# A change to a kernel

A Trainium2 kernel in raw Bass. Each change is traced through the code before it is run; then its result is given, and at the end why.

## The inputs

From the reference program:

~~~python
D_MODEL = 1024
BATCH = 1
SEQ = 256
DEPTH = 2
HEAD_DIM = 64
N_FOX = 6
N_DSA = 5
N_SB = 5
N_IDX_HEADS = 8
IDX_DIM = 64
TOPK_MAX = 256
N_MEM = 256
N_CA_HEADS = 4
CA_HEAD_DIM = 128
D_FF = 2816
ROPE_THETA = 10000.0
Q_BLOCK = 128
NORM_EPS = 1e-6
N_BRANCH = 3
HALF_STEP = 0.5
FGATE_BIAS_OFFSET = 3.0
FOX_W = N_FOX * HEAD_DIM
DSA_W = N_DSA * HEAD_DIM
SB_W = N_SB * HEAD_DIM
CA_W = N_CA_HEADS * CA_HEAD_DIM
IN_SPLITS = (3 * FOX_W, N_FOX, 3 * DSA_W, N_IDX_HEADS * IDX_DIM, IDX_DIM, N_IDX_HEADS, 3 * SB_W, N_BRANCH * D_MODEL)
D_IN = 3 * FOX_W + N_FOX + 3 * DSA_W + N_IDX_HEADS * IDX_DIM + IDX_DIM + N_IDX_HEADS + 3 * SB_W + N_BRANCH * D_MODEL
MIX_WIDTH = D_MODEL
SSD_HEADS = 8
SSD_HEAD_DIM = 64
SSD_INNER = SSD_HEADS * SSD_HEAD_DIM
SSD_GROUPS = 2
SSD_STATE = 128
SSD_CONV = 4
SSD_CHUNK = 256
SSD_XBC = SSD_INNER + 2 * SSD_GROUPS * SSD_STATE
SC_HEADS = 4
SC_HEAD_DIM = 64
SC_WIDTH = SC_HEADS * SC_HEAD_DIM
SC_CONV = 3
NSA_HEADS = 4
NSA_HEAD_DIM = 64
def setup_inputs(seed=0):
    out = dict(first_inputs(seed))
    for name, value in second_inputs(seed + 1).items():
        if name != "x":
            out[name + "_2"] = value
    return out
def setup_inputs(seed=0):
    import zlib
    import numpy as np
    out = dict(_drawn_inputs(seed))
    spreads = {}
    factors = {'ca_norm': 6.855,
     'mem_norm': 6.093,
     'ssd_d_2': 5.052,
     'ssd_norm_w_2': 3.205,
     'cmp_k_pos_2': 64.0,
     'cmp_v_pos_2': 28.475,
     'ffn_norm_w_2': 3.147,
     'ffn_conv_b_2': 3.199,
     'final_norm_w_2': 8.691,
     'ffn2_norm': 3.374}
    for name, (base, spread) in spreads.items():
        noise = np.random.default_rng([zlib.crc32(name.encode()), seed]).standard_normal(out[name].shape)
        drawn = base * np.exp(spread * noise) if base else spread * noise
        out[name] = jnp.asarray(drawn.astype(out[name].dtype))
    for name, factor in factors.items():
        out[name] = (out[name] * factor).astype(out[name].dtype)
    return out
~~~

## The kernel

This version passes the check below. Parts that the changes do not touch are left out, as marked.

~~~python
import numpy as np
import concourse.bass as bass
from concourse import mybir
import itertools
from contextlib import ExitStack
F32 = mybir.dt.float32
I32 = mybir.dt.int32
ALU = mybir.AluOpType
ACT = mybir.ActivationFunctionType
AX = mybir.AxisListType
P = 128
D = 1024
S = 256
T = S // P
C = D // P
# ... lines 16 to 28 left out
TRI = S + P
# ... lines 30 to 39 left out
SSD_H, SSD_W = 8, 512
# ... lines 41 to 97 left out
class Banks:
# ... lines 99 to 132 left out
    def released(self, name="dve_released"):
        return self.n.value(name) + sum(r == name for _, r in self.queue)
def build(nc, io, out, plan, found):
# ... lines 136 to 138 left out
    with ctx:
# ... lines 140 to 144 left out
        xg = sb("xg", [P, C, S])
        hT = sb("hT", [P, C, S])
        memN = sb("memN", [P, C, S])
# ... lines 148 to 152 left out
        arena = sb("arena", [P, 11100])
# ... lines 154 to 216 left out
        xbc, scm = ca(8, S), ca(6, S)
# ... lines 218 to 224 left out
        pair_aside = [ca(3, P) for _ in range(3)]
        g3 = gates[:, :, :].rearrange("p a b -> p (a b)")
        cg = Carve(g3)
        mT, cbT, xdt, zE = cg(SSD_H, TRI), cg(2, TRI), cg(T, SSD_W), cg(4, S)
# ... lines 229 to 240 left out
        gate_places = {name: v_.rearrange("p (k two) s -> p k (two s)", two=2)
# ... lines 242 to 249 stand in the diff
        cg = Carve(g3)
# ... lines 251 to 267 left out
        sem = {name: ctx.enter_context(nc.semaphore(name)) for name in (
            [f"weights_in{r}" for r in range(RING)]
            + ["ident_in", "ones_in", "consts_in"] + [f"x_in{k}" for k in range(4)] + [f"first_in{k}" for k in range(3)] + [
# ... lines 271 to 292 left out
               "sums_made", "pair_read", "pair_staged", "product_done", "snapped", "t_ready", "tg_ready", "turn_done", "turn_kept",
               "halves_turned", "turned_used", "keys_turned", "keys_doubled", "kv_doubled",
# ... lines 295 to 301 stand in the diff
               "mem_squared", "mem_rstd_done", "mem_scaled", "mem_ready", "memg_ready", "memt_ready", "weighed",
               "softplus_in", "softplus_out",
# ... lines 304 to 328 left out
        GATE_PLACES = ("gates", "xg", "gates", "scores", "xg")
# ... lines 330 to 334 left out
        VALUES1 = [(O_SV, V_S), (O_DV, V_D)]
        TOK1_A = [[(O_FV + 256, P + N_FOX, V_F + 256), (O_IW, N_IDX, V_IW)],
# ... lines 337 to 344 stand in the diff
        TOK2 = [(Z_DT, 8, 0), (Z_VS, HD, 8), (Z_VW, HD, 8 + HD), (Z_NG, 12, 8 + 2 * HD)]
        EARLY = 4
# ... lines 347 to 367 left out
        def tile_parts(tiles):
            parts = []
            for j, (_, _, cols) in enumerate(tiles):
                a = j * P
                for o, w in cols:
                    parts.append((a, o, w))
                    a += w
            return parts
        def tok_parts(cols):
            parts, a = [], 0
            for o, w, _ in cols:
# ... lines 379 to 391 left out
        sum_slots, gate_slots, pair_slots, first_slots, fox_slots = [], [], [], [], []
# ... lines 393 to 406 left out
        class Loader:
# ... lines 408 to 416 left out
            def cols(self, w, l, parts, used_by):
                r = self.slot(used_by)
                v = ring[r][:, :].rearrange("p (c n) -> p c n", n=S)
                for a, o, width in parts:
                    self.sp.dma_start(v[:, :, a:a + width], w[l, :, o:o + width].rearrange("(c p) n -> p c n", p=P))\
                        .then_inc(sem[f"weights_in{r}"], 16)
# ... lines 423 to 439 left out
            def ffn_s(self, w_gu, w_down, l, between=None, early=EARLY_S):
                for f in range(1 if between else 0, N_F):
                    self.cols(w_gu, l, [(0, f * P, P), (P, f * P + D_FF, P)],
# ... lines 443 to 446 left out
            def ffn2_s(self, w_gu, w_down, l):
                for p in LOADS2:
                    f = ORDER2[p]
                    w = min(P, D_FF2 - f * P)
                    self.cols(w_gu, l, [(0, f * P, w), (w, f * P + D_FF2, w)],
# ... lines 452 to 473 left out
        def _(sp):
            n = Counts()
            ld = Loader(sp, n)
# ... lines 477 to 485 left out
            ld.first()
            first_quarter(sp, 3, (1,))
            sp.dma_start(consts[:, P:3 * P], io["consts"][:, P:3 * P]).then_inc(sem["ones_in"], 16)
            for l in range(DEPTH):
                ld.ffn_s(io["ffn1_w_gu"], io["ffn1_w_down"], l, None if l else tables, EARLY_S if l else EARLY_FIRST)
                for tiles in pairs(FIRST1):
                    ld.cols(io["w_in"], l, tile_parts(tiles), ("proj_done", len(tiles)))
                for tiles in PAIRS1:
                    ld.cols(io["w_in"], l, tile_parts(tiles), ("product_done", 7))
                for o, _ in VALUES1:
                    ld.cols(io["w_in"], l, [(0, o, S)], ("product_done", 7))
                for cols in TOK1_A:
                    ld.cols(io["w_in"], l, tok_parts(cols), ("proj_done", T))
                for tiles in GATES_A:
                    ld.cols(io["w_in"], l, tile_parts(tiles), ("first_paired", 1))
                ld.cols(io["w_in"], l, [(0, O_FV, S)], ("fox_paired", 1))
                for tiles in GATES_C:
                    ld.cols(io["w_in"], l, tile_parts(tiles), ("gate_done", len(tiles)))
                for tiles in GATE_PAIRS:
                    ld.cols(io["w_in"], l, tile_parts(tiles), ("gate_paired", 1))
                for tiles in GATES_D:
                    ld.cols(io["w_in"], l, tile_parts(tiles), ("gate_done", len(tiles)))
                for m in range(0, C, 2):
                    r = ld.slot(("proj_done", 6))
# ... lines 510 to 519 left out
                for q in range(4):
                    ld.cols(io["w_out"], l, [(0, 2 * P * q, 2 * P)], ("product_done", 7))
                for w in ("ca_w_kv", "ca_w_q"):
                    for j in range(2):
                        ld.cols(io[w], l, [(0, 2 * P * j, 2 * P)], ("product_done", 7))
                for j in range(2):
                    ld.cols(io["ca_w_kv"], l, [(0, CA_W + 2 * P * j, 2 * P)], ("product_done", 7))
                ld.down(io["ca_w_o"], l, CA_W)
                ld.ffn_s(io["ffn2_w_gu"], io["ffn2_w_down"], l)
# ... lines 529 to 536 stand in the diff
                    v = ring[r][:, :].rearrange("p (j n) -> p j n", n=P)
                    for k, w in enumerate(("cmp_k_w1_2", "cmp_v_w1_2")):
# ... lines 539 to 541 left out
                for tiles in SLOTS2C:
                    ld.cols(io["w_in_2"], l, tile_parts(tiles), ("proj_done", len(tiles)))
                for tiles in SLOTS2Z:
                    ld.cols(io["w_in_2"], l, tile_parts(tiles), ("pair_done", 1))
                ld.down(io["w_out_2"], l, D, OUT2)
                ld.ffn2_s(io["ffn_w_up_2"], io["ffn_w_down_2"], l)
# ... lines 548 to 570 left out
        def _(pe):
            n = Counts()
            banks = Banks(n, where)
            slots = Slots(n)
            def free(kind, releaser="dve_released"):
                last = banks.oldest()
                if last:
                    pe.wait_ge(sem[last[0]], last[1])
                return bank[banks.take(kind, releaser)]
# ... lines 580 to 597 left out
            def norm_step(tile):
                two = two_norms[0]
                sums_at, factors_at = (0.5 if late[0] else 0), (1.5 if two else 1)
                if x_turned[0]:
                    sums_at, factors_at = 1, 1.5
                if tile == sums_at:
# ... lines 604 to 607 left out
                    for src, a in ((hT, 0), (a4, T)) if two else ((hT, 0),):
# ... lines 609 to 615 left out
                elif tile == factors_at:
                    if two:
# ... lines 618 to 621 left out
                    for src, a in ((rstd, 0), (rstd2, S)) if two else ((rstd, 0),):
# ... lines 623 to 676 left out
            def proj1():
                for i, tiles in enumerate(pairs(FIRST1)):
# ... lines 679 to 681 left out
                    for j in range(len(tiles)):
                        k = 2 * i + j
                        b = free("proj_done")
                        up(b, view, j * P, P, xg, first=(k == 0), tile=k).then_inc(sem["proj_done"], 1)
# ... lines 686 to 700 left out
                        pe.wait_ge(sem["dve_released"], first_read)
# ... lines 702 to 824 left out
            def first_tiles(view, loaded):
                two = [free("up_done") for _ in range(2)]
# ... lines 827 to 961 left out
            def ffn2_s():
                gu0, gate0, snap0 = n.value("gu_ready"), n.value("gate_ready"), n.value("snapped")
                for p, f in enumerate(ORDER2[:EARLY2]):
# ... lines 965 to 970 left out
                    for half in range(2 if f < 21 else 1):
                        b = free("up_done")
                        up(b, view, half * P, P, xg, first=(p == 0 and half == 0)).then_inc(sem["up_done"], 1)
                        norm_step(2 * p + half)
                pe.wait_ge(sem["t_ready"], n("t_ready"))
                for q in range(len(ORDER2) - EARLY2):
# ... lines 977 to 987 left out
                    if q == 1:
                        pe.wait_ge(sem["dve_released"], banks.released())
# ... lines 990 to 1061 left out
                            last[i].then_inc(sem["attn_done"], 1)
# ... lines 1063 to 1080 left out
                pe.matmul(b[:, S + 8:S + 16], incl, lf[:, 1, :], start=False, stop=True).then_inc(sem["attn_done"], 1)
# ... lines 1082 to 1084 left out
            def attention1():
# ... lines 1086 to 1103 left out
                      .then_inc(sem["attn_done"], 1)
# ... lines 1105 to 1112 left out
                        .then_inc(sem["attn_done"], 1)
# ... lines 1114 to 1140 left out
                        .then_inc(sem["attn_done"], 1)
# ... lines 1142 to 1159 left out
                        .then_inc(sem["attn_done"], 1)
                outputs_kept = banks.released()
                banks.first((6, 7, 5))
                for m in range(C):
# ... lines 1164 to 1173 left out
                        pe.wait_ge(sem["dve_released"], outputs_kept)
                    two = [free("proj_done") for _ in range(2)]
# ... lines 1176 to 1196 left out
                        pe.wait_ge(sem["dve_released"], branches_read)
# ... lines 1198 to 1220 left out
            def memory():
# ... lines 1222 to 1262 left out
                        mm.then_inc(sem["attn_done"], 1)
# ... lines 1264 to 1285 left out
                kept = banks.released("act_released") - CA_H
# ... lines 1287 to 1294 left out
                    mm.then_inc(sem["attn_done"], 1)
                weighed = banks.released() - CA_H
                down(coT, CA_H, lambda k: (sem["dve_released"], weighed + k + 1))
            def mixer2():
                def tiles_of(slots_, kind="proj_done", releaser="dve_released", between=None):
                    for tiles in slots_:
                        view, loaded = slots.next(len(tile_parts(tiles)))
                        view = view.rearrange("p (c n) -> p c n", n=S)
                        pe.wait_ge(*loaded)
                        for j, (name, i, _) in enumerate(tiles):
# ... lines 1305 to 1307 left out
                            if name == "kv":
                                h_known()
                                banks.widen()
                            b = free(kind, releaser)
                            up(b, view, j * P, P, xg if early else hT, first=(name == "sc" and i == 0),
# ... lines 1313 to 1322 left out
                                mm.then_inc(sem["attn_done"], 1)
# ... lines 1324 to 1332 left out
                def pair_of(k):
                    b11, b12, b21, b22 = hT[:, 0:4, 0:P], hT[:, 0:4, P:S], hT[:, 4:8, 0:P], hT[:, 4:8, P:S]
                    t1, t2, t3, t4 = (Th[:, i, :, :] for i in range(4))
                    slots.next(2)
                    pair_slots.append((slots.r, slots.loaded))
                    a11, a12, a21, a22 = blocks_up(slots.r)
                    s1, s2, s3, s4 = sums_of(0, P, 4, [pair_places[k]])
                    x_, y_ = (free("pair", "act_released") for _ in range(2))
                    if k == 0:
                        pe.wait_ge(sem["pair_turned"], n("pair_turned"))
                    pe.wait_ge(sem["pair_sums"], n("pair_sums"))
                    for out_, a, b_ in ((x_[:, 0:P], a12, b21), (x_[:, P:S], s2, t2), (x_[:, S:S + P], a22, t4),
                                        (x_[:, S + P:2 * S], s1, t1), (y_[:, 0:P], a11, b11), (y_[:, P:S], s3, t3),
                                        (y_[:, S:S + P], s4, b22)):
                        for c in range(4):
# ... lines 1348 to 1356 stand in the diff
                    for kT in (ksT, kwT):
                        pair_heads(lambda b, j, h: pe.matmul(
# ... lines 1359 to 1385 left out
                          start=True, stop=True).then_inc(sem["attn_done"], 1)
                keys_kept = banks.released()
# ... lines 1388 to 1390 left out
                        spread_row(b[:, 0:S], h, 32 * (h % 4), 32, S, True, True).then_inc(sem["attn_done"], 1)
                spread_sums(range(4))
                tiles_of(SLOTS2C[2:3], between=lambda: spread_sums(range(4, SSD_H)))
                pe.wait_ge(sem["dve_released"], keys_kept)
                b = free("attn_done")
                for t in range(T):
                    for i in range(2):
                        a = (2 * t + i) * 32
# ... lines 1399 to 1405 stand in the diff
                    for i in range(4):
                        mm = pe.transpose(b[:, i * P:(i + 1) * P], xbc[:, i, t * P:(t + 1) * P], ident)
                    mm.then_inc(sem["attn_done"], 1)
                pe.wait_ge(sem["sigmoid_out"], n("sigmoid_out"))
                for g in range(2):
                    b = free("attn_done")
# ... lines 1412 to 1418 stand in the diff
                    b = free("attn_done")
                    weigh_pair(b, [causal_parts([xdt[:, t, HD * h:HD * (h + 1)] for t in range(T)], mT[:, h, :])
                                   for h in (2 * i, 2 * i + 1)]).then_inc(sem["attn_done"], 1)
# ... lines 1422 to 1433 left out
                pe.wait_ge(sem["act_released"], banks.released("act_released"))
# ... lines 1435 to 1440 left out
                        .then_inc(sem["attn_done"], 1)
                pe.wait_ge(sem["operand_ready"], n("operand_ready"))
                b = free("attn_done")
                for t in range(T):
                    mm = pe.matmul(b[:, t:t + 1], zE[:, 0, t * P:(t + 1) * P], ones[:, 0:1], start=True, stop=True)
                mm.then_inc(sem["attn_done"], 1)
# ... lines 1447 to 1452 left out
                mm.then_inc(sem["attn_done"], 1)
# ... lines 1454 to 1473 left out
            pe.transpose(b[:, 0:16], rows1[0:16, :], ident[0:16, 0:16]).then_inc(sem["attn_done"], 1)
# ... lines 1475 to 1491 left out
            def turn_back(half, t):
                b = free("attn_done")
                for j in range(4):
                    c = 4 * (j // 2) + 2 * half + j % 2
                    mm = pe.transpose(b[:, j * P:(j + 1) * P], xg[:, c, t * P:(t + 1) * P], ident)
                mm.then_inc(sem["attn_done"], 1)
# ... lines 1498 to 1522 left out
        def _(act):
# ... lines 1524 to 1526 left out
            def norm(order=range(4), two=False, gained=None):
                for k in order:
                    act.wait_ge(sem["x_ready"], n("x_ready"))
                    if k == 3 and gained:
                        act.activation(xg[:, 6, :], xT[:, 6, :], ACT.Copy, scale=gained(6))
                        act.activation(xg[:, 7, :], xT[:, 7, :], ACT.Copy, scale=gained(7)).then_inc(sem["xg_ready"], 1)
# ... lines 1533 to 1573 left out
            def pair_copied(k):
                act.wait_ge(sem["pair_done"], n("pair_done"))
                x_, y_ = (seen("act", "pair") for _ in range(2))
                act.activation(pair_kept[k].rearrange("p a b -> p (a b)"), x_[:, :], ACT.Copy)\
                   .then_inc(sem["act_released"], 1)
                act.activation(pair_aside[k].rearrange("p a b -> p (a b)"), y_[:, 0:3 * P], ACT.Copy)\
                   .then_inc(sem["act_released"], 1)
                act.drain().then_inc(sem["pair_copied"], 1)
# ... lines 1582 to 1778 left out
            def loads2(l, part):
# ... lines 1780 to 1804 left out
                else:
# ... lines 1806 to 1808 left out
                    dv = io["ssd_d_2"][l].rearrange("(i two) -> two i", two=2)
# ... lines 1810 to 1818 left out
            for l in range(DEPTH):
# ... lines 1820 to 1851 left out
                    act.wait_ge(sem["attn_done"], n("attn_done"))
# ... lines 1853 to 1866 left out
                for c in range(C):
                    ins = act.activation(memG[:, c, :], memN[:, c, :], ACT.Copy, scale=gain("mem", l, c))
# ... lines 1869 to 1890 left out
                norm((2, 0, 3, 1), two=(l == DEPTH - 1),
                     gained=(lambda c: gain("ffn1", l + 1, c)) if l + 1 < DEPTH else None)
            for l in range(DEPTH):
                turn_halves(itertools.chain(*SLOTS2A), ROPED2, xr2)
# ... lines 1895 to 1897 left out
                for k in range(2):
                    src = kvT[HD * k:HD * k + HD, 0, :]
# ... lines 1900 to 1910 stand in the diff
                act.drain().then_inc(sem["cmp_kept"], 1)
                sigmoids((hidE[:, :, :], 2.0 * float(np.sqrt(2.0 / np.pi))))
                for a, b in ((0, 6), (6, 8)):
                    act.wait_ge(sem["sigmoid_in"], n("sigmoid_in"))
                    act.activation(xbc[:, a:b, :], xbc[:, a:b, :], ACT.Silu).then_inc(sem["sigmoid_out"], 1)
                    if a == 0:
# ... lines 1917 to 1926 stand in the diff
                turned([pcT], range(1), S)
# ... lines 1928 to 1930 left out
            tiles = where["attn_done"]
            act.wait_ge(sem["rstd_done"], 2 + 7 * DEPTH)
            for half in range(2):
                act.wait_ge(sem["attn_done"], len(tiles) - 2 + 2 * half)
# ... lines 1935 to 1940 left out
        def _(pool):
# ... lines 1942 to 2015 left out
            def fox_sums(l):
                sums_at("xg", *fox_slots[l]).then_inc(sem["fox_sums"], 1)
# ... lines 2018 to 2029 left out
            def pair_added(i, aside):
# ... lines 2031 to 2039 left out
            def gate_adds(q):
                kept_ = "gate_kept_v" if q == len(GATE_PAIRS) - 1 else "gate_kept"
                pool.wait_ge(sem[kept_], n(kept_))
                pair_added(12 + 2 * q, q % 2)
# ... lines 2044 to 2046 left out
            def first_adds():
                pool.wait_ge(sem["first_kept"], n("first_kept"))
                pair_added(9, 0)
# ... lines 2050 to 2096 left out
            def ffn2_s(l):
                gu0, snap0 = n.value("gu_ready"), n.value("snapped")
                def taps(p):
                    d = ups[:, p % 4, :]
                    pool.wait_ge(sem["up_tapped"], n("up_tapped"))
                    pool.tensor_tensor(d[:, 1:S], d[:, 1:S], up_parts[:, 1, 0:S - 1], ALU.add)
                    pool.drain()
                    pool.wait_ge(sem["up_tapped"], n("up_tapped"))
                    pool.tensor_tensor(d[:, 2:S], d[:, 2:S], up_parts[:, 0, 0:S - 2], ALU.add)                        .then_inc(sem["up_convolved"], 1)
                pool.memset(guT[0:HD, N_F - 1, :], 0.0)
                for p in range(EARLY2 - 1):
                    taps(p)
                due = [(max(ORDER2.index(2 * j), ORDER2.index(2 * j + 1)), j) for j in range(N_J)]
                for p in range(EARLY2, len(ORDER2)):
# ... lines 2111 to 2120 left out
                    taps(p)
# ... lines 2122 to 2126 left out
            def pair_turned():
# ... lines 2128 to 2132 left out
                pool.drain()
                pool.tensor_tensor(t2, b22, t1, ALU.subtract)
# ... lines 2135 to 2146 stand in the diff
                pool.tensor_tensor(s1, a21, a22, ALU.add)
                pool.tensor_tensor(s3, a11, a21, ALU.subtract)
                pool.drain()
                pool.tensor_tensor(s2, s1, a11, ALU.subtract)
                pool.drain()
                pool.tensor_tensor(s4, a12, s2, ALU.subtract).then_inc(sem["pair_sums"], 1)
            def pair_adds(k):
                g = pair_kept[k].rearrange("p a (b s) -> p (a b) s", s=P)
                p1, p7, p3 = (pair_aside[k][:, i, :] for i in range(3))
                pool.wait_ge(sem["pair_copied"], n("pair_copied"))
                pool.tensor_tensor(p3, p3, g[:, 3, :], ALU.add)
                pool.tensor_tensor(g[:, 0:2, :], g[:, 0:2, :], p1.unsqueeze(1).to_broadcast([P, 2, P]), ALU.add)
                pool.drain()
                pool.tensor_tensor(p7, p7, g[:, 1, :], ALU.add)
                pool.drain()
                pool.tensor_tensor(g[:, 2:4, :], g[:, 2:4, :], p7.unsqueeze(1).to_broadcast([P, 2, P]), ALU.add)
                pool.tensor_tensor(g[:, 1, :], g[:, 1, :], p3, ALU.add)
                pool.drain().then_inc(sem["pair_added"], 1)
            for l in range(DEPTH):
                if l:
# ... lines 2167 to 2177 stand in the diff
            power(rstd[:, :], ms[:, :], 2)
        @block.vector
        def _(v):
            n = Counts()
            def ts(out_, in_, s1, s2, op0, op1=None):
                if op1 is None:
                    return v.tensor_scalar(out_, in_, s1, None, op0=op0)
                return v.tensor_scalar(out_, in_, s1, s2, op0=op0, op1=op1)
            def tt(out_, a, b, op):
                return v.tensor_tensor(out_, a, b, op)
            def stt(out_, in0, s, in1, op0, op1):
                return v.scalar_tensor_tensor(out_, in0, s, in1, op0=op0, op1=op1)
# ... lines 2190 to 2198 left out
            def turn_x(step, cs):
                b11, b12, b21, b22 = xg[:, 0:4, 0:P], xg[:, 0:4, P:S], xg[:, 4:8, 0:P], xg[:, 4:8, P:S]
# ... lines 2201 to 2213 left out
            def boundary(kind, gained, scale=1.0, turn=False):
                for k in range(4):
# ... lines 2216 to 2218 left out
                    if kind == "turned":
                        ts(xg[:, 2 * k, :], b[:, 0, :], gained(2 * k), None, ALU.mult)
                        ts(xg[:, 2 * k + 1, :], b[:, 1, :], gained(2 * k + 1), None, ALU.mult)\
# ... lines 2222 to 2228 left out
                    stt(xs, b, scale, xs, ALU.mult, ALU.add).then_inc(sem["x_ready"], 1)
                    v.drain()
                    ts(xg[:, 2 * k, :], xT[:, 2 * k, :], gained(2 * k), None, ALU.mult)
                    ts(xg[:, 2 * k + 1, :], xT[:, 2 * k + 1, :], gained(2 * k + 1), None, ALU.mult)\
# ... lines 2233 to 2244 left out
            def two_factors():
# ... lines 2246 to 2251 left out
                ts(ms[:, :], rstd2[:, :], 1.0 / D, EPS, ALU.mult, ALU.add).then_inc(sem["ms_done"], 1)
# ... lines 2253 to 2258 left out
            def row_means():
                v.wait_ge(sem["mean_summed"], n("mean_summed"))
                ts(ms[:, :], bank[4][:, 0:T], 1.0 / D, EPS, ALU.mult, ALU.add).then_inc(sem["ms_done"], 1)
# ... lines 2262 to 2278 left out
            def rope_angles(part):
# ... lines 2280 to 2297 left out
                else:
                    ts(ang, ang, 3.1415925, -3.1415925, ALU.min, ALU.max).then_inc(sem["sin_in"], 1)
                v.drain()
            ROPE_AT = {8: 0, 9: 1, 12: 2, 13: 3, 18: 4, 19: 5, 20: 6}
            def mem_work(f):
                if f == 8:
                    v.wait_ge(sem["mem_squared"], n("mem_squared", T))
                    ts(mem_ms[:, :], mem_ss[:, :], 1.0 / D, EPS, ALU.mult, ALU.add).then_inc(sem["ms_done"], 1)
# ... lines 2306 to 2367 left out
                        .then_inc(sem["dve_released"], 1)
# ... lines 2369 to 2371 left out
                        .then_inc(sem["dve_released"], 1)
# ... lines 2373 to 2434 left out
            def boundary_s(kind, gained, scale, rope=False, last_products=None, turn=False):
# ... lines 2436 to 2445 left out
                def half(p):
# ... lines 2447 to 2467 left out
                    stt(x22, p5, scale, x22, ALU.mult, ALU.add).then_inc(sem["x_ready"], 1)
# ... lines 2469 to 2472 left out
                    stt(x11, p2, scale, x11, ALU.mult, ALU.add).then_inc(sem["x_ready"], 1)
# ... lines 2474 to 2517 left out
            def ffn2_s(l):
# ... lines 2519 to 2521 left out
                        .then_inc(sem["dve_released"], 1)
# ... lines 2523 to 2526 left out
                            .then_inc(sem["dve_released"], 1)
                        v.drain().then_inc(sem["up_raw"], 1)
                def conv(p):
                    d, src, c = e4[:, p % 4, :], a4[:, p % 4, :], 66 + ORDER2[p]
                    v.wait_ge(sem["gate_tapped"], n("gate_tapped"))
                    stt(d[:, 1:S], src[:, 0:S - 1], col(l, c + 44), d[:, 1:S], ALU.mult, ALU.add)
                    v.drain()
                    stt(d[:, 2:S], src[:, 0:S - 2], col(l, c), d[:, 2:S], ALU.mult, ALU.add).then_inc(sem["conv_done"], 1)
# ... lines 2535 to 2582 left out
                    ins.then_inc(sem["dve_released"], 1)
# ... lines 2584 to 2589 left out
            def proj1():
# ... lines 2591 to 2595 left out
                        ALU.mult, ALU.mult).then_inc(sem["dve_released"], 1)
# ... lines 2597 to 2607 left out
                for q, tiles in enumerate(PAIRS1):
# ... lines 2609 to 2632 left out
                    ts(d1[:, 0:P], ra, s1, None, ALU.mult).then_inc(sem["pair_read"], 1)
# ... lines 2634 to 2653 left out
                tt(hi, p45, p7.unsqueeze(1).to_broadcast([P, T, P]), ALU.add).then_inc(sem["dve_released"], 1)
# ... lines 2655 to 2665 left out
                        ins.then_inc(sem["dve_released"], 1)
# ... lines 2667 to 2673 left out
                 .then_inc(sem["dve_released"], 1)
                v.tensor_copy(gate_aside[q % 2], y_[:, 0:3 * P]).then_inc(sem["dve_released"], 1)
                v.drain().then_inc(sem["gate_kept_v"], 1)
            def less_max(p, t, heads, w):
# ... lines 2678 to 2680 left out
                ts(m, m, -1.0, None, ALU.mult).then_inc(sem["exp_in"], 1)
# ... lines 2682 to 2688 left out
                    v.wait_ge(sem["attn_done"], n("attn_done"))
# ... lines 2690 to 2692 left out
                    v.tensor_copy(d[p0:p1, :], b[p0:p1, 0:S]).then_inc(sem["dve_released"], 1)
# ... lines 2694 to 2701 left out
                 .then_inc(sem["dve_released"], 1)
# ... lines 2703 to 2709 left out
                    v.wait_ge(sem["attn_done"], n("attn_done"))
# ... lines 2711 to 2737 left out
                    v.wait_ge(sem["attn_done"], n("attn_done"))
                    tt(zS[:, h, :], seen("dve", "attn_done")[:, 0:TRI], lbS[:, h, :], ALU.add)\
                        .then_inc(sem["dve_released"], 1)
                v.drain().then_inc(sem["exp_in"], 1)
                v.wait_ge(sem["attn_done"], n("attn_done"))
# ... lines 2743 to 2749 left out
                        v.wait_ge(sem["attn_done"], n("attn_done"))
# ... lines 2751 to 2754 left out
                        ins.then_inc(sem["dve_released"], 1)
# ... lines 2756 to 2760 left out
                        v.wait_ge(sem["attn_done"], n("attn_done"))
# ... lines 2762 to 2764 left out
                            .then_inc(sem["dve_released"], 1)
# ... lines 2766 to 2798 left out
                        v.wait_ge(sem["attn_done"], n("attn_done"))
# ... lines 2800 to 2803 left out
                            .then_inc(sem["dve_released"], 1)
# ... lines 2805 to 2825 left out
                            .then_inc(sem["dve_released"], 1)
# ... lines 2827 to 2845 left out
            def out1(gained):
                for q in range(4):
# ... lines 2848 to 2864 left out
                    ts(xg[:, 2 * q, :], xT[:, 2 * q, :], gained(2 * q), None, ALU.mult)
# ... lines 2866 to 2868 left out
                    ts(xg[:, 2 * q + 1, :], xT[:, 2 * q + 1, :], gained(2 * q + 1), None, ALU.mult)\
# ... lines 2870 to 2877 left out
            def memory():
# ... lines 2879 to 2902 left out
                for i in range(2):
                    for t in range(T):
                        v.wait_ge(sem["attn_done"], n("attn_done"))
                        ts(csc[:, t, 2 * i:2 * i + 2, :], seen("dve", "attn_done")[:, :].rearrange("p (h k) -> p h k", h=2),
                           P ** -0.5, None, ALU.mult).then_inc(sem["dve_released"], 1)
# ... lines 2908 to 2934 left out
                    make_sums()
# ... lines 2936 to 2949 stand in the diff
                        v.wait_ge(sem["halves_turned"], n("halves_turned"))
# ... lines 2951 to 2960 left out
                    ins.then_inc(sem["dve_released"], 1)
                def tiles_of(slots_):
                    for name, i, _ in itertools.chain(*slots_):
                        v.wait_ge(sem["proj_done"], n("proj_done"))
# ... lines 2965 to 2970 stand in the diff
                    v.drain()
                tiles_of(SLOTS2A[2:])
# ... lines 2973 to 2984 left out
                for k in range(2):
                    for half in range(2):
                        at = 242 + 16 * k + 8 * half
                        tt(cmpX[:, k, 8 * half:8 * half + 8, 0:N_CMP],
                           kv_two[:, k, 16 * half:16 * (half + N_CMP)].rearrange("p (n j two) -> p j n two", j=8, two=2)
                           [:, :, :, 0],
                           vecs2[:, l, at:at + 8].unsqueeze(2).to_broadcast([P, 8, N_CMP]), ALU.add)
# ... lines 2992 to 2997 stand in the diff
                        for g in sharing(NSA_H):
                            v.wait_ge(sem["attn_done"], n("attn_done"))
                            stt(nsc[:, t, NSA_H * k + g[0]:NSA_H * k + g[1] + 1:2, 0:w],
                                seen("dve", "attn_done")[:, :].rearrange("p (h k) -> p h k", h=2)[:, :, 0:w], HD ** -0.5,
                                K("causal", P * (1 - t), 2 * P).unsqueeze(1).to_broadcast([P, 2, w]), ALU.mult, ALU.add)\
                                .then_inc(sem["dve_released"], 1)
                v.wait_ge(sem["softplus_out"], n("softplus_out"))
                stt(lfn[:, :, :], lf2[:, :, :], 0.0, lf3[:, :, :], ALU.max, ALU.add)
                v.drain()
                v.wait_ge(sem["exp_out"], n("exp_out"))
                for t in range(T):
                    stt(lf[:, t, :], lfn[:, t, :], -1.0, anegs[:, :], ALU.mult, ALU.mult)
# ... lines 3010 to 3016 stand in the diff
                    d = yT[:, 4 + i, :]
                    ts(d, scm[:, 4 + i, :], vecs2[:, l, 64 + i:65 + i], None, ALU.mult)
                    for back in (1, 2):
                        v.drain()
                        c_ = 64 + i - 2 * back
                        stt(d[:, back:S], scm[:, 4 + i, 0:S - back], vecs2[:, l, c_:c_ + 1], d[:, back:S],
                            ALU.mult, ALU.add)
                    v.drain()
                    tt(d, d, scm[:, i, :], ALU.mult)
                tiles_of(SLOTS2C[0:1])
                v.wait_ge(sem["attn_done"], n("attn_done"))
                b = seen("dve", "attn_done")
                v.tensor_copy(hid[:, :, :], b[:, 0:32].rearrange("p (i n) -> p i n", n=16)).then_inc(sem["dve_released"], 1)
# ... lines 3030 to 3033 left out
                ts(e_, e_, 0.044715, 1.0, ALU.mult, ALU.add)
                v.drain()
                tt(e_, e_, h_, ALU.mult).then_inc(sem["sigmoid_in"], 1)
                v.wait_ge(sem["attn_done"], n("attn_done"))
# ... lines 3038 to 3044 left out
                v.drain().then_inc(sem["hidden_made"], 1)
                tiles_of([SLOTS2C[1][1:2]])
                v.drain().then_inc(sem["sigmoid_in"], 1)
                v.wait_ge(sem["attn_done"], n("attn_done"))
# ... lines 3049 to 3053 left out
                ins.then_inc(sem["dve_released"], 1)
                for h in range(SSD_H):
                    if h == 4:
                        tiles_of([SLOTS2C[2][0:1]])
                    v.wait_ge(sem["attn_done"], n("attn_done"))
                    b = seen("dve", "attn_done")
                    stt(mT[:, h, 0:S], b[:, 0:S], cq[:, 0, h:h + 1], K("causal_t", 0, S), ALU.subtract, ALU.add)
                    stt(mT[:, h, S:TRI], b[:, P:S], cq[:, 1, h:h + 1], K("causal_t", S, TRI), ALU.subtract, ALU.add)\
                        .then_inc(sem["dve_released"], 1)
# ... lines 3063 to 3066 left out
                v.wait_ge(sem["attn_done"], n("attn_done"))
                b = seen("dve", "attn_done")[:, 0:T * NSA_H * 16].rearrange("p (t h n) -> p t h n", t=T, h=NSA_H)
                for t in range(T):
                    ins = stt(cmpS[:, t, :, 0:N_CMP], b[:, t, :, 0:N_CMP], HD ** -0.5,
                              K("cmpneg", 16 * t, 16 * t + N_CMP).unsqueeze(1).to_broadcast([P, NSA_H, N_CMP]),
                              ALU.mult, ALU.add)
                ins.then_inc(sem["dve_released"], 1)
# ... lines 3074 to 3081 left out
                    v.wait_ge(sem["attn_done"], n("attn_done"))
                    tt(xdt[:, t, :].rearrange("p (h d) -> p h d", d=HD),
                       seen("dve", "attn_done")[:, :].rearrange("p (h d) -> p h d", d=HD),
                       lfn[:, t, :].unsqueeze(2).to_broadcast([P, SSD_H, HD]), ALU.mult).then_inc(sem["dve_released"], 1)
                for g in range(2):
                    v.wait_ge(sem["attn_done"], n("attn_done"))
# ... lines 3088 to 3109 left out
                    v.wait_ge(sem["attn_done"], n("attn_done"))
                    stt(yT[:, i, :], xbc[:, i, :], bcast[:, b0 + 16 + i:b0 + 17 + i], seen("dve", "attn_done")[:, 0:S],
                        ALU.mult, ALU.add).then_inc(sem["dve_released"], 1)
# ... lines 3113 to 3128 left out
                v.wait_ge(sem["z_ready"], 2 * (l + 1))
# ... lines 3130 to 3137 left out
                tt(zE[:, 0, :], zE[:, 0, :], zE[:, 1, :], ALU.add).then_inc(sem["operand_ready"], 1)
# ... lines 3139 to 3141 left out
                v.wait_ge(sem["attn_done"], n("attn_done"))
                ts(ms[:, :], seen("dve", "attn_done")[:, 0:T], 1.0 / SSD_W, EPS, ALU.mult, ALU.add)\
                    .then_inc(sem["dve_released"], 1)
                v.drain().then_inc(sem["ms_done"], 1)
                v.wait_ge(sem["attn_done"], n("attn_done"))
# ... lines 3147 to 3154 left out
            v.wait_ge(sem["attn_done"], n("attn_done"))
# ... lines 3156 to 3182 left out
            ts(ms[:, :], seen("dve", "norm_done")[:, 0:T], 1.0 / D, EPS, ALU.mult, ALU.add).then_inc(sem["ms_done"], 1)
            v.wait_ge(sem["rstd_done"], 2 + 7 * DEPTH)
            tiles = where["attn_done"]
            for half in range(2):
                v.wait_ge(sem["attn_done"], n("attn_done", half + 1))
# ... lines 3188 to 3190 left out
            assert n.value("attn_done") == len(tiles) - 1
# ... lines 3192 to 3207 left out
        io = {k[3:]: nc.dram_tensor(k, a.shape, _mybir.dt.from_np(a.dtype), kind="ExternalInput").ap()
              for k, a in arrays.items()}
# ... lines 3210 to 3215 left out
~~~

## The check

Each version is built for the chip and then run in the instruction-level simulator with its race detector on. The run must end, and the outputs must be finite and agree with the reference within bounds. A version can fail by a data race, a semaphore race, a deadlock, NaN or inf, wrong values, a read of memory that it has not written, or a refusal by the build. The simulator fills memory that was never written with NaN and refuses most reads of bytes that still belong to an earlier tile.

## Change 1, to the kernel above

~~~diff
--- before.py
+++ after.py
@@ -242,8 +242,9 @@
                        for name, v_ in (("xg", xg[:, :, :]), ("gates", gates[:, 16:24, :]), ("scores", ixs))}
         exp_warm = sb("exp_warm", [P, 1])
         gate_aside = [a4[:, :, :].rearrange("p a b -> p (a b)")[:, 3 * P * k:3 * P * (k + 1)] for k in range(2)]
-        pair_places = [v_[:, :, :].rearrange("p (k two) s -> p k (two s)", two=2) for v_ in (memN, xg, memN)]
-        pair_kept = [scm[:, 4:6, :], zE[:, 0:2, :], zE[:, 2:4, :]]
+        pair_places = [v_[:, :, :].rearrange("p (k two) s -> p k (two s)", two=2) for v_ in (xg, memN, xg, memN)]
+        pair_kept = [zE[:, 0:2, :], scm[:, 4:6, :], zE[:, 0:2, :], zE[:, 2:4, :]]
+        pair_aside = [pair_aside[k] for k in (1, 0, 1, 2)]
         merged_t = [t_[:, a:a + 2, :].rearrange("p a (b s) -> p (a b) s", s=P) for t_ in (b4, e4) for a in (0, 2)]
         cw = Carve(work, T * CA_H * S)
         memory_t = [cw(4, P) for _ in range(4)]
@@ -295,7 +296,7 @@
                "rstd2_done", "value_kept", "value_added", "tokens_kept", "first_sums", "first_paired", "first_kept", "first_added", "fox_sums", "fox_paired", "fox_kept", "fox_added",
                "h_ready",
                "gate_sigmoid", "gate_spread",
-               "pair_turned", "pair_sums", "pair_done", "pair_copied", "pair_added", "z_ready", "hidden_made",
+               "pair_turned", "gained_used", "pair_sums", "pair_done", "pair_copied", "pair_added", "z_ready", "hidden_made",
                "pairs_kept", "scores_kept", "gate_turned", "gate_sums", "gate_paired", "gate_kept", "gate_kept_v", "gate_added",
                "gates_ready",
                "gate_ready",
@@ -337,8 +338,8 @@
                   [(O_SV + 256, HD, V_S + 256), (O_DV + 256, HD, V_D + 256)]]
         Z2, X2, S2, Q2 = whole("z", Z_Z, 4), whole("xbc", Z_X, 8), whole("sc", Z_SC, 6), whole("nq", Z_Q, 2)
         KV2, KW2 = ("kv", 0, [(Z_KC, P)]), ("kw", 0, [(Z_KS, HD), (Z_KW, HD)])
-        SLOTS2A = [S2[0:2], S2[2:4], [KV2, KW2], Q2, X2[0:2]]
-        SLOTS2B = [S2[4:6]]
+        SLOTS2A = [S2[0:2], S2[2:4], [KV2, KW2], Q2]
+        SLOTS2B = [X2[0:2], S2[4:6]]
         SLOTS2C = [X2[2:4], X2[4:6], X2[6:8]]
         SLOTS2Z = [Z2[0:2], Z2[2:4]]
         OUT2 = (4, 5, 6, 7, 0, 1, 2, 3)
@@ -529,8 +530,10 @@
             for l in range(DEPTH):
                 for tiles in SLOTS2A:
                     ld.cols(io["w_in_2"], l, tile_parts(tiles), ("proj_done", len(tiles)))
+                for tiles in SLOTS2B[0:1]:
+                    ld.cols(io["w_in_2"], l, tile_parts(tiles), ("pair_done", 1))
                 ld.cols(io["w_in_2"], l, tok_parts(TOK2), ("proj_done", T))
-                for tiles in SLOTS2B:
+                for tiles in SLOTS2B[1:]:
                     ld.cols(io["w_in_2"], l, tile_parts(tiles), ("pair_done", 1))
                 for half in range(2):
                     r = ld.slot(("cmp_done", 1))
@@ -1348,9 +1351,10 @@
                             mm = pe.matmul(out_, a[:, c, :], b_[:, c, :], start=(c == 0), stop=(c == 3))
                     mm.then_inc(sem["pair_done"], 1)
                 tiles_of(SLOTS2A)
+                pair_of(0)
                 tokens(len(TOK2), 148, hT)
-                pair_of(0)
-                pe.wait_ge(sem["dve_released"], banks.released() - 2)
+                pair_of(1)
+                pe.wait_ge(sem["dve_released"], banks.released())
                 pe.wait_ge(sem["keys_doubled"], n("keys_doubled"))
                 for t in range(T):
                     w = P * (t + 1)
@@ -1399,7 +1403,7 @@
                         mm = pe.matmul(b[:, a:a + 32], nqT[:, i, t * P:(t + 1) * P],
                                        cmp_keys[:, :, :].rearrange("p a b -> p (a b)"), start=True, stop=True)
                 mm.then_inc(sem["attn_done"], 1)
-                pair_of(1)
+                pair_of(2)
                 pe.wait_ge(sem["sigmoid_out"], n("sigmoid_out", 3))
                 for t in range(T):
                     b = free("attn_done")
@@ -1412,7 +1416,7 @@
                     pe.matmul(b[:, 0:S], xbc[:, 4 + g, 0:P], xbc[:, 6 + g, :], start=True, stop=True)
                     pe.matmul(b[:, S:TRI], xbc[:, 4 + g, P:S], xbc[:, 6 + g, P:S], start=True, stop=True)\
                       .then_inc(sem["attn_done"], 1)
-                pair_of(2)
+                pair_of(3)
                 pe.wait_ge(sem["operand_ready"], n("operand_ready"))
                 wide = banks.narrow()
                 for i in range(SSD_H // 2):
@@ -1900,11 +1904,12 @@
                     act.activation(kv_two[0:HD, k, :], src, ACT.Copy)
                     ins = act.activation(kv_two[HD:P, k, 0:S - 1], src[:, 1:S], ACT.Copy)
                 ins.then_inc(sem["kv_doubled"], 1)
+                pair_copied(0)
                 not_read(T + 6)
                 sigmoids((g12[:, :, :], 1.0))
                 softplus(lf3[:, :, :], lf3[:, :, :])
                 exps(anegs[:, :])
-                pair_copied(0)
+                pair_copied(1)
                 exps_less_max(nsc, 0, 2 * NSA_H, P)
                 act.wait_ge(sem["cmp_done"], n("cmp_done", 2))
                 act.activation(cmpG, seen("act", "cmp_tile")[:, 0:P], ACT.Copy).then_inc(sem["act_released"], 1)
@@ -1917,10 +1922,10 @@
                         exps(mT[:, :, :])
                 exps_less_max(nsc, 1, 2 * NSA_H, S)
                 exps(cmpS[:, :, :, 0:N_CMP])
-                pair_copied(1)
                 pair_copied(2)
-                n("pair_added")
-                for k in (1, 2):
+                pair_copied(3)
+                n("pair_added", 2)
+                for k in (2, 3):
                     act.wait_ge(sem["pair_added"], n("pair_added"))
                     act.activation(pair_kept[k], pair_kept[k], ACT.Silu).then_inc(sem["z_ready"], 1)
                 turned(npT, range(2 * NSA_H), TRI)
@@ -2135,12 +2140,15 @@
                 pool.drain()
                 pool.tensor_tensor(t4, b21, t2, ALU.subtract).then_inc(sem["pair_turned"], 1)
             def pair_sums(l, k):
-                r, loaded = pair_slots[3 * l + k]
-                if k == 1:
+                r, loaded = pair_slots[4 * l + k]
+                if k == 0:
+                    pool.wait_ge(sem["gained_used"], n("gained_used"))
+                if k == 2:
+                    pool.wait_ge(sem["pair_done"], 4 * l + 1)
                     pool.wait_ge(sem["keys_turned"], n("keys_turned"))
                     pool.wait_ge(sem["hidden_made"], n("hidden_made"))
-                if k == 2:
-                    pool.wait_ge(sem["pair_done"], 3 * l + 1)
+                if k == 3:
+                    pool.wait_ge(sem["pair_done"], 4 * l + 2)
                 pool.wait_ge(sem[loaded[0]], loaded[1])
                 a11, a12, a21, a22 = blocks_up(r)
                 s1, s2, s3, s4 = sums_of(0, P, 4, [pair_places[k]])
@@ -2167,11 +2175,13 @@
                     power(rstd[:, :], ms[:, :], 2)
                 pair_turned()
                 pair_sums(l, 0)
+                pair_sums(l, 1)
                 pair_adds(0)
-                pair_sums(l, 1)
+                pair_adds(1)
                 pair_sums(l, 2)
-                pair_adds(1)
+                pair_sums(l, 3)
                 pair_adds(2)
+                pair_adds(3)
                 power(rstd[:, :], ms[:, :], 2)
                 power(rstd[:, :], ms[:, :], 2)
                 ffn2_s(l)
@@ -2936,14 +2946,17 @@
             def mixer2(l):
                 b0 = 16 + 24 * l
                 taps = lambda a: vecs2[:, l, a:a + 1]
+                def conv(i, src):
+                    d = xbc[:, i, :]
+                    ts(d, src, taps(40 + i), taps(48 + i), ALU.mult, ALU.add)
+                    for back in (1, 2, 3):
+                        v.drain()
+                        ins = stt(d[:, back:S], src[:, 0:S - back], taps(40 + i - 8 * back), d[:, back:S],
+                                  ALU.mult, ALU.add)
+                    return ins
                 def place(name, i, b):
                     if name == "xbc":
-                        d = xbc[:, i, :]
-                        ts(d, b[:, 0:S], taps(40 + i), taps(48 + i), ALU.mult, ALU.add)
-                        for back in (1, 2, 3):
-                            v.drain()
-                            ins = stt(d[:, back:S], b[:, 0:S - back], taps(40 + i - 8 * back), d[:, back:S],
-                                      ALU.mult, ALU.add)
+                        ins = conv(i, b[:, 0:S])
                     elif name == "sc" and i < 4:
                         ins = tt(scm[:, i, :], b[:, 0:S], rbc[:, :], ALU.mult)
                     else:
@@ -2965,6 +2978,7 @@
                         place(name, i, seen("dve", "proj_done"))
                 normed(row_factors if l else two_factors)
                 tiles_of(SLOTS2A[0:2])
+                v.drain().then_inc(sem["gained_used"], 1)
                 if l == 0:
                     for c in range(C):
                         stt(xT[:, c, :], xT[:, c, :], gains[:, 80 + c:81 + c], topw[:, 0, :], ALU.mult, ALU.mult)
@@ -2992,6 +3006,9 @@
                 v.tensor_copy(cmpX[:, :, 0:16, N_CMP], kv_two[:, :, 0:16])
                 v.tensor_copy(cmpX[:, :, 16, :], kv_two[:, :, 0:16])
                 v.drain().then_inc(sem["operand_ready"], 1)
+                v.wait_ge(sem["pair_added"], 4 * l + 1)
+                for i in range(2):
+                    conv(i, pair_kept[0][:, i, :])
                 for t in range(T):
                     w = P * (t + 1)
                     for k in range(2):
@@ -3010,7 +3027,7 @@
                 v.drain()
                 decays_repeated(1.0)
                 less_max(nsc[:, 0, :, 0:P], 0, 8, P)
-                v.wait_ge(sem["pair_added"], 3 * l + 1)
+                v.wait_ge(sem["pair_added"], 4 * l + 2)
                 tt(scm[:, 4:6, :], scm[:, 4:6, :], scm[:, 2:4, :], ALU.mult)
                 v.drain()
                 for i in range(2):
~~~

### Trace

1. The hunks, in order.
- `pair_places` becomes (xg, memN, xg, memN). `pair_kept` gains `zE[:, 0:2, :]` in front. `pair_aside` becomes buffers 1, 0, 1, 2.
- A semaphore `gained_used` is added.
- `X2[0:2]` moves from `SLOTS2A` to the front of `SLOTS2B`.
- The loader places X2[0:2] before the token columns, released by `pair_done`.
- PE issues `pair_of(0)` before `tokens`, then `pair_of(1)`. The wait loses its `- 2`, and later pairs become 2 and 3.
- ACT gets `pair_copied(0)` after `kv_doubled`, and `n("pair_added", 2)`.
- Pool uses index `4 * l + k`, and its waits are regrouped. `pair_adds` and `pair_sums` are reordered for four pairs.
- DVE gets `conv(i, src)`, the `gained_used` increment, a wait `4 * l + 1` with two convs, and `4 * l + 2` before scm.

2. Ring order. Does the loader match PE? For one layer the loader gives S2[0:2], S2[2:4], KV/KW, Q2, X2[0:2], TOK2, S2[4:6], the cmp slots, C and Z. PE takes four slots in `tiles_of(SLOTS2A)`, then `pair_of(0)`, `tokens`, `pair_of(1)`, and cmp later. The two agree. `slots.next(2)` expects two parts, and a pair of whole tiles loads two. `pair_slots` receives four entries a layer, so l=1, k=0 reads entry 4, which is correct.

3. Counts of `proj_done`. SLOTS2A now holds 2+2+2+2 = 8 tiles, so ACT's `turn_halves` walks 8. The remainder is T plus the six SLOTS2C tiles, and `not_read(T + 6)` still says that. DVE's `tiles_of(SLOTS2A[2:])` walks KV, KW and two Q tiles, so no `proj_done` is awaited for xbc 0 and 1. `ld.cols(... ("pair_done", 1))` releases in the order X, S, Z, Z, which is PE's order.

4. xg as the first place for sums. Who still reads xg when Pool writes it? PE reads it in `up(b, view, j * P, P, xg if early else hT, ...)`, and `h_known()` is called at `kv`, so the sc tiles are the early ones. DVE waits for `proj_done` of those four tiles in `tiles_of(SLOTS2A[0:2])`, then issues `v.drain().then_inc(sem["gained_used"], 1)`. Pool does `pool.wait_ge(sem["gained_used"], n("gained_used"))`, reaching 1 for l=0 and 2 for l=1. A matmul's increment fires at completion, so PE's xg reads are over. DVE's own earlier xg accesses precede the drain. The definition of `early` is not printed, but nothing shown contradicts this reading.

5. The moved guards. Old k=1 used xg behind `keys_turned` and `hidden_made`, and those waits now stand only at k=2. Does something of the keys or the hidden layer live in xg, or in the zE bytes that pair 0 now fills earlier? The homes of `xr2`, `kv_two`, `cmpX` and `hid` are in lines left out, as is the second `Carve(g3)`. In the first carve mT takes 8·384 = 3072 elements, cbT 768 and xdt 1024, so zE begins at 4864. No printed line shows an overlap at that offset. This place stays open, as the main risk.

6. Reuse of the sums. Pair 2 overwrites xg after `pool.wait_ge(sem["pair_done"], 4 * l + 1)`, which is pair 0's last matmul. Pair 3 overwrites memN after `4 * l + 2`, which is pair 1. For l=1, pair 1 writes memN after pair 3 of l=0. Pool itself waited for `pair_copied` of that pair, which follows its `pair_done`. PE matmuls complete in program order, so the counts identify pairs.

7. zE[0:2] and aside buffer 1 serve pairs 0 and 2. ACT copies pair 2 only after `exps_less_max(nsc, 1, ...)` and `exps(cmpS...)`. The cmpS operands come from DVE after the convs, which are earlier on the same queue and followed by many drains. So DVE's reads of `pair_kept[0]` precede ACT's rewrite. Pool's `pair_adds(0)` ended with `pool.drain().then_inc(sem["pair_added"], 1)`, which DVE awaited, so the aside bytes are ordered too.

8. The conv. Is its operand in the right form? `pair_kept[0][:, i, :]` is [P, 256] fp32 in SBUF, and `pair_adds` views it as two tiles of two halves. scm[4:6] was consumed in that form. Taps 40+i, 32+i, 24+i and 16+i and bias 48+i are unchanged. Each stt follows a `v.drain()` after its predecessor. Tile 1's first write touches another row. The Skill warns that a DVE read after write needs a wait. The two convs' last stt results are read by ACT's Silu only after the third `sigmoid_in`, raised by a `v.drain()` well behind them.

9. Cycle check.
- Pair 0: DVE raises `gained_used` without needing a pair. Pool makes sums 0 and then sums 1, where sums 1 waits only for its load. PE multiplies pair 0, ACT copies it after `kv_doubled`, which follows from kv tiles already projected, and Pool adds.
- DVE waits at `4 * l + 1` after `operand_ready`, past the kv tiles. Nothing in pair 0's chain needs a later DVE instruction.
- Pair 1: ACT's copy follows sigmoids of g12 and softplus of lf3, which need token values. DVE must read those before this wait, in lines 2973 to 2984, left out. Its later wait is `4 * l + 2`, after `softplus_out`, which ACT gives before `pair_copied(1)`.
- PE's `banks.released()` without `- 2` now covers the two token banks also. Their DVE reads need only tokens, issued before, so the wait is met provided those reads stand in the left-out lines before the conv.

10. PSUM. Pair 0 takes two banks with `free("pair", "act_released")`. A later `free` waits for the oldest holder, and ACT's first release comes from `pair_copied(0)`, which needs no later PE work. `seen("act", "pair")` walks the same order.

11. The tail of ACT. `n("pair_added", 2)` skips two, and the loop over k = 2, 3 then waits for 4l+3 and 4l+4. Pool raises exactly four a layer. `pair_kept[2]` and `[3]` are zE[0:2] and zE[2:4], the same bytes Silu used before. DVE's `z_ready` target of 2·(l+1) still holds.

12. Weighing. Counts, ring order, wait targets and buffer reuse agree across all engines in the printed lines. The riskiest new access is Pool's early write of xg for pair 0. It is closed for PE's reads by `pool.wait_ge(sem["gained_used"], n("gained_used"))`. The residue is a data race, if a left-out buffer of the keys or hidden layer shares xg or zE. The forecast is a pass.

Verdict before the run: it passes the check (chance of passing: 66 in 100).

### Result

The version passed the check. It also gave the right result on a Trainium2 chip.

## Why change 1 passed

A near version failed with a data race:

~~~text
RaceCondition: Single-core race (core 0)
READ(arena) without proper synchronization with prior op WRITE(arena) which is DVE instruction #2281, but this READ is only synchronized with DVE instructions through #2279.
Prior Instruction I-21051 : DVE TensorTensor out=[dt.float32@arena_set+3840:[[11100, 128], [1, 256]]] in=[dt.float32@a4_set:[[1024, 128], [1, 256]], dt.float32@a4_set+256:[[1024, 128], [1, 256]]] op=AluOpType.add 
[cut]
~~~

From that version to this one:

~~~diff
--- before.py
+++ after.py
@@ -1355,5 +1355,5 @@
                 tokens(len(TOK2), 148, hT)
                 pair_of(1)
-                pe.wait_ge(sem["dve_released"], banks.released() - 2)
+                pe.wait_ge(sem["dve_released"], banks.released())
                 pe.wait_ge(sem["keys_doubled"], n("keys_doubled"))
                 for t in range(T):
~~~

The weak place is PE's wait between the projections and the first key scores. `banks.released()` counts only `dve_released`. The pair banks are taken with `"act_released"`, so they add nothing, and `- 2` leaves out the last two DVE releases, which are the T = 2 token tiles.

In the kernel before the change, the two `X2[0:2]` tiles stood between `Q2` and the tokens. The reduced count therefore still reached two DVE releases beyond the last query tile. This change moves `X2[0:2]` into a pair, so with `- 2` the count ends at the last query tile's own release.

The near version's message shows what that costs. A read of arena is synchronized only through DVE #2279, while #2281, an add of two a4 rows into `arena_set+3840`, is still unordered. Likely this is the rotary sum of a query tile, written after the release of its bank, and PE's score matmul reads it. The message as printed does not name the reader, and the lines that show which instruction `ins` carries the release are left out.

With the full `banks.released()`, PE waits for two token releases as well. They come later on DVE's in-order queue, behind the last write of the query tiles. The rule comes from the code and the message: a bank release orders only what DVE finished by then, so a tile made after it needs a later count.

The trace in hindsight. The forecast was right. Step 9 met the deciding line, "now covers the two token banks also", but tested it only for a deadlock. It never asked what the larger count protects, so the closest race went unexamined, and step 12 named the xg write as riskiest instead.



Step 5 left overlaps of zE and xg open, and step 9 rested on lines 2973 to 2984, which are left out. The clean run settles both for the checker: no race was reported and the run ended. The right result on the chip agrees, but does not prove the ordering there.

To carry over. When a tile group is moved out from between a producer and a wait such as `banks.released() - 2`, recount which release the wait now ends on, and check whether the data read afterwards is written before that release or after it.
